# A change to a kernel

A Trainium2 kernel in raw Bass. Each change is traced through the code before it is run; then its result is given, and at the end why.

## The inputs

From the reference program:

~~~python
D_MODEL = 1024
BATCH = 1
SEQ = 256
DEPTH = 2
BRANCH_WIDTH = 512
N_BRANCHES = 3
SWA_Q_HEADS = 8
SWA_KV_HEADS = 2
SWA_GROUP = SWA_Q_HEADS // SWA_KV_HEADS
SWA_HEAD_DIM = BRANCH_WIDTH // SWA_Q_HEADS
WINDOW = 128
N_BUCKETS = 32
MAX_DISTANCE = 128
CONV_CHANNELS = BRANCH_WIDTH
CONV_WIDTH = 31
MLA_HEADS = 8
MLA_Q_RANK = 256
MLA_KV_RANK = 128
MLA_NOPE_DIM = 64
MLA_ROPE_DIM = 32
MLA_V_DIM = BRANCH_WIDTH // MLA_HEADS
ROPE_THETA = 10000.0
Q_BLOCK = 128
D_FF = 4 * D_MODEL
EPS = 1e-6
NEG_INF = -1e30
IN_SPLIT_SIZES = (
    SWA_Q_HEADS * SWA_HEAD_DIM,
    SWA_KV_HEADS * SWA_HEAD_DIM,
    SWA_KV_HEADS * SWA_HEAD_DIM,
    2 * CONV_CHANNELS,
    MLA_Q_RANK,
    MLA_KV_RANK,
    MLA_ROPE_DIM,
    N_BRANCHES * D_MODEL,
)
IN_COLS = sum(IN_SPLIT_SIZES)
IN_SPLIT_POINTS = tuple(sum(IN_SPLIT_SIZES[: i + 1]) for i in range(len(IN_SPLIT_SIZES) - 1))
GRID_W = 64
CTX_LEN = 256
RET_HEADS = 4
RET_DK = 128
RET_DV = 128
RET_CHUNK = 128
NA_HEADS = 8
def setup_inputs(seed=0):
    out = dict(first_inputs(seed))
    for name, value in second_inputs(seed + 1).items():
        if name != "x":
            out[name + "_2"] = value
    return out
def setup_inputs(seed=0):
    import zlib
    import numpy as np
    out = dict(_drawn_inputs(seed))
    spreads = {}
    factors = {'swa_sinks': 7.705,
     'g_q_norm': 8.0,
     'g_kv_norm': 4.817,
     'b_dw': 2.871,
     'b_conv_ln': 5.753,
     'ctx_2': 3.421,
     'b_mod_2': 5.042,
     'ab_log_decay_2': 28.64,
     'ab_rpb_2': 64.0,
     'pool_scale_2': 5.812,
     'moe_b_r1_2': 40.706,
     'moe_b_r2_2': 46.406}
    for name, (base, spread) in spreads.items():
        noise = np.random.default_rng([zlib.crc32(name.encode()), seed]).standard_normal(out[name].shape)
        drawn = base * np.exp(spread * noise) if base else spread * noise
        out[name] = jnp.asarray(drawn.astype(out[name].dtype))
    for name, factor in factors.items():
        out[name] = (out[name] * factor).astype(out[name].dtype)
    return out
~~~

## The kernel

This version passes the check below. Parts that the changes do not touch are left out, as marked.

~~~python
from contextlib import ExitStack
import numpy as np
# ... lines 3 to 8 stand in the diff
AX = mybir.AxisListType
P = 128
T = 256
D = 1024
KT = D // P
LAYERS = 2
HEADS = 8
HD = 64
EPS = 1e-6
LN_EPS = 1e-5
# ... lines 19 to 25 left out
EXPERTS, GROUPS, PER_GROUP = 32, 4, 8
RET = 4
GRID = 64
POOL_SIZES = (2, 4, 8, 16)
CW = 4096
RING = 4
MLP_CHUNKS = 16
# ... lines 33 to 36 left out
def layer_order():
# ... lines 38 to 43 left out
    order += [("branch", 0), ("mod", 10), ("branch", 1), ("mod", 11), ("branch", 2), ("out", 0), ("out", 1)]
    return order + [("mlp", c) for c in range(MLP_CHUNKS)]
# ... lines 46 to 60 left out
def chunk_mlp(layer):
    return chunk_of(layer, "mlp")
# ... lines 63 to 69 left out
PARAM, N_PARAM = columns([
    ("g_final", KT), ("g_mix", 2 * KT), ("g_mlp", 2 * KT), ("g_q", 2 * 2), ("g_kv", 2),
# ... lines 72 to 88 left out
def shape_constants():
# ... lines 90 to 133 left out
    for g, w in enumerate(POOL_SIZES):
        lo, hi = np.clip(t - w // 2, 0, T), np.clip(t + w - w // 2, 0, T)
        counts[:, g] = 1.0 / (hi - lo)
    return c, c2, counts.reshape(P, 4 * T)
class Signals:
# ... lines 139 to 142 left out
    def sem(self, kind):
        if kind not in self.sems:
            self.sems[kind] = self.stack.enter_context(self.nc.semaphore(kind))
        return self.sems[kind]
    def give(self, ins, kind, *key):
        assert self.owner.setdefault(kind, self.engine) == self.engine, f"{kind}: one engine raises a semaphore"
        self.count[kind] = self.count.get(kind, 0) + 1
        if key:
            self.at[(kind, *key)] = (kind, self.count[kind])
        ins.then_inc(self.sem(kind), 1)
        return self.count[kind]
    def note(self, event, kind, value):
        self.at[event] = (kind, value)
    def of(self, *event):
        if self.counted:
            return self.counted[event]
        return self.at.get(event, ("not_counted_yet", 1))
    def wait(self, eng, *event):
        kind, value = self.of(*event)
        eng.wait_ge(self.sem(kind), value)
    def base(self, kind, value=None):
        if value is not None:
            self.count[kind] = value
        return self.count.get(kind, 0)
def two_blocks_kernel(nc, stream, experts, tokens, ctx_tokens, params, consts, consts2, pool_counts, positions,
                      na_bias, out, counted):
    stack = ExitStack()
    with stack:
# ... lines 171 to 183 stand in the diff
        con = sb("con", [P, N_CONST])
        pos_i = sb("pos_i", [P, T + 2], I32)
        banks = [stack.enter_context(nc.psum_tensor(f"bank{i}", [P, 512], F32)) for i in range(4)]
        sums = [stack.enter_context(nc.psum_tensor(f"sums{i}", [P, 512], F32)) for i in range(4)]
        def prm(name, i=0, n=1):
            a = PARAM[name][0] + i
            return par[:, a:a + n]
        def cst(name, i=0, n=None):
            a, b = CONST[name]
            return con[:, a + i:(b if n is None else a + i + n)]
        ident, ones = cst("ident"), cst("ones")
        def carve(tensor, spec):
            at, views = 0, {}
            for name, *dims in spec:
                n = int(np.prod(dims))
                v = tensor[:, at:at + n]
                if len(dims) > 1:
                    v = v.rearrange("p (a b) -> p a b", a=dims[0])
                views[name] = v
                at += n
            return views
        A = carve(arena, [("qa", 4, T), ("ka", T), ("va", 2, P), ("cq", 2, T), ("ckv", T), ("qn", 4, T),
                          ("qp", 2, T), ("kn", 4, T), ("kp", T), ("vc", 2, 512),
# ... lines 207 to 212 stand in the diff
        PL = carve(arena, [("pad", 1, T + 16), ("lvl", 2, T + 16), ("z", KT, T), ("counts", 4, T)])
        gates = wide[:, 0:24 * T].rearrange("p (a b) -> p a b", a=24)
        wbias = wide[:, 24 * T:32 * T].rearrange("p (h a b) -> p h a b", h=HEADS, a=2)
        W2 = carve(wide, [("nbias", HEADS, 6 * GRID), ("decay", RET, 384), ("qd", 8, T), ("state", 8, P)])
        M = carve(wide, [("by_token", 2, D), ("gathered", KT, GROUP_OF * SLOTS), ("place", 2, GROUP_OF * SLOTS),
                         ("weighted", 2, GROUP_OF * 2 * SLOTS), ("turned", 512), ("y", 512), ("silu", T), ("hidden", T)])
        weight_of = smax[:, 0, 0:64].rearrange("p (t e) -> p t e", t=2)
        member = smax[:, 0, 64:128].rearrange("p (t e) -> p t e", t=2)
        rank = smax[:, 0, 128:192].rearrange("p (t e) -> p t e", t=2)
        rounds_i = sb("rounds", [P, 2], I32)
        hid = smax
        def flat2(v):
            return v.rearrange("p a b -> p (a b)")
# ... lines 226 to 231 left out
        mod = [sb(f"mod{i}", [P, 48, 2]) for i in range(2)]
        loggam = small[:, 0:8]
        cond = sb("cond", [P, KT, 32])
        block = stack.enter_context(nc.Block())
        fills = {"n": 0, "free": [None] * 4}
        def bank_of(*fill):
            kind_bank = S.of("bank", *fill)
            return banks[kind_bank[1] % 4]
        def open_bank(pe, *fill):
            b = fills["n"] % 4
            last = fills["free"][b]
            if last is not None:
                S.wait(pe, "read", *last)
            S.note(("bank", *fill), "bank", b)
            fills["free"][b] = fill
            fills["n"] += 1
            return banks[b]
# ... lines 249 to 253 left out
        def read(kind, value, *fill):
            S.note(("read", *fill), kind, value)
        @block.sync
        def _(sp):
            S.engine = "sync"
            def load_chunk(n, frees=None):
                if n >= RING:
                    S.wait(sp, "chunk_used", n - RING)
                if n == C_POOL:
                    S.wait(sp, "moe_summed", 0)
                sp.dma_start(ring[:, n % RING, :], stream[n]).then_inc(S.sem(f"slot_landed{n % RING}"), 16)
            def load_experts(i):
                S.wait(sp, "chunk_used", C_POOL - 1 if i == 0 else C_POOL)
                def turn(it, turn_no):
                    for q in range(EXPERT_CHUNKS * GROUP_OF):
# ... lines 269 to 275 left out
                        sp.dma_start(ring[:, q % RING, :], src).then_inc(S.sem(f"moe{i}_landed{q % RING}"), 16)
                turn(0, 0)
                with sp.Fori(1, TURNS) as g:
# ... lines 279 to 281 left out
                with sp.If(more > 0):
                    with sp.Fori(0, more) as rnd:
                        with sp.Fori(0, TURNS) as g:
# ... lines 285 to 289 left out
            while n < N_CHUNKS:
                mlp = [l for l in range(LAYERS) if n == chunk_mlp(l) + RING]
                if n == C_POOL:
                    load_experts(0)
                if mlp:
                    kind, done = S.of("mlp_done_base", mlp[0])
                    with sp.Fori(0, MLP_CHUNKS // 4 - 1) as i:
                        for j in range(4):
                            sp.wait_ge(S.sem("mlp_chunk_done"), i * 4 + (done + j + 1))
                            src = stream[bass.ds(i * 4 + (n + j), 1), :, :].rearrange("a p c -> p (a c)")
                            sp.dma_start(ring[:, (n + j) % RING, :], src)\
                              .then_inc(S.sem(f"slot_landed{(n + j) % RING}"), 16)
                    n += MLP_CHUNKS - RING
# ... lines 303 to 310 left out
        def _(pool):
# ... lines 312 to 318 left out
            S.wait(pool, "x_added", 1, "mlp")
            pool.dma_start(B["con2"], consts2).then_inc(S.sem("consts2_landed"), 16)
            pool.dma_start(W2["nbias"], na_bias).then_inc(S.sem("na_bias_landed"), 16)
            S.wait(pool, "x_normed", "final")
            pool.dma_start(scratch[:, :, :], ctx_tokens).then_inc(S.sem("ctx_landed"), 16)
# ... lines 324 to 328 left out
        def _(pe):
            S.engine = "tensor"
            def chunk(n):
                pe.wait_ge(S.sem(f"slot_landed{n % RING}"), 16 * (n // RING + 1))
# ... lines 333 to 335 left out
            def product(dst, terms, first=True):
                for i, (a, b) in enumerate(terms):
                    mm = pe.matmul(dst, a, b, start=(first and i == 0), stop=(i == len(terms) - 1))
                return mm
            def over_features(src, tiles, *fill, halves=1, squares_of=None):
                bank = open_bank(pe, *fill)
                if squares_of:
                    for k in range(0, tiles[0], 2):
                        S.wait(pe, "squares", *squares_of, k // 2)
# ... lines 345 to 377 left out
            def latent_up(l):
# ... lines 379 to 384 left out
                for i in range(2):
                    bank = open_bank(pe, "qn", l, i)
                    for j in range(2):
                        c = (2 * i + j) * P
                        mm = product(bank[:, j * T:(j + 1) * T], [(wq[:, k, c:c + P], cq[:, k, :]) for k in range(2)])
                    filled(mm, "qn", l, i)
                for i in range(2):
                    bank = open_bank(pe, "qp", l, i)
                    for j in range(2):
                        c = 512 + 256 * j + i * P
                        mm = product(bank[:, j * T:(j + 1) * T], [(wq[:, k, c:c + P], cq[:, k, :]) for k in range(2)])
                    filled(mm, "qp", l, i)
                for i in range(2):
                    bank = open_bank(pe, "kn", l, i)
                    for j in range(2):
                        c = (2 * i + j) * P
                        mm = product(bank[:, j * T:(j + 1) * T], [(wkv[:, c:c + P], ckv)])
                    filled(mm, "kn", l, i)
                for t in range(2):
                    bank = open_bank(pe, "vc", l, t)
                    mm = product(bank[:, :], [(ckv[:, t * P:(t + 1) * P], wkv[:, 512:1024])])
                    filled(mm, "vc", l, t)
                used_with(n, *S.at[("filled", "vc", l, 1)])
            def scores(l, u):
# ... lines 409 to 423 left out
                for t, (c0, c1, nk) in enumerate([(0, P, P), (P, 3 * P, T)]):
                    mm = product(bank[:, c0:c1], [(q[:, t * P:(t + 1) * P], k[:, 0:nk]) for q, k in pairs])
                filled(mm, "s", l, u)
            def turn(l, u):
                S.wait(pe, "probs", l, u)
                bank = open_bank(pe, "t", l, u)
                for i in range(3):
                    mm = transposed(bank[:, i * P:(i + 1) * P], smax[:, u % 4, i * P:(i + 1) * P])
                filled(mm, "t", l, u)
            state = {}
            def weigh(l, u):
# ... lines 435 to 439 left out
                pT = smax[:, 4 + u % 2, :]
                product(bank[a:a + HD, 0:P], [(v[:, 0, c:c + HD], pT[:, 0:P])])
                mm = product(bank[a:a + HD, P:T], [(v[:, 0, c:c + HD], pT[:, P:T]), (v[:, 1, c:c + HD], pT[:, T:3 * P])])
# ... lines 443 to 446 left out
            def branch(l, n, y):
                c = chunk_of(l, "branch", BRANCH_ORDER.index(n))
                w = chunk(c).rearrange("p (k c) -> p k c", k=4)
                for i in range(4):
                    bank = open_bank(pe, "branch", l, n, i)
                    for j in range(2):
                        m = (2 * i + j) * P
                        mm = product(bank[:, j * T:(j + 1) * T], [(w[:, k, m:m + P], y[:, k, :]) for k in range(4)])
                    filled(mm, "branch", l, n, i)
                used_with(c, *S.at[("filled", "branch", l, n, 3)])
            def to_model(src, chunk_at, wait_for, *fill):
                for i in range(4):
# ... lines 459 to 465 left out
                    for j in range(2):
                        c = (column_pair_from + j) * P
                        mm = product(bank[:, j * T:(j + 1) * T], [(w[:, k, c:c + P], src(k)) for k in range(KT)])
                    filled(mm, *fill, i)
                    used_with(n, *S.at[("filled", *fill, i)])
            def zero_sums(*read_by):
                if read_by:
                    S.wait(pe, *read_by)
                zero = S_zero
# ... lines 475 to 485 stand in the diff
                        S.wait(pe, "read", *fills["free"][b])
            def mlp(l):
                n0 = chunk_mlp(l)
                banks_free()
# ... lines 490 to 510 stand in the diff
                    for j in range(1, 4):
                        up(i, j)
                        down(i, j - 1)
                    down(i, 3)
                S.base("filled", fb + MLP_CHUNKS)
                S.base("mlp_chunk_done", db + MLP_CHUNKS)
                for c in range(MLP_CHUNKS):
                    used_with(n0 + c, "mlp_chunk_done", db + c + 1)
                fills["n"] = 0
                for b in range(4):
                    fills["free"][b] = ("mlp_last", l, b)
                    S.note(("read", "mlp_last", l, b), "mlp_hidden", rb + MLP_CHUNKS - 3 + b)
                S.note(("mlp_summed", l), "mlp_chunk_done", db + MLP_CHUNKS)
            def mod_site(l, c):
                if c < MOD_CHUNKS:
# ... lines 526 to 529 left out
                    elif l:
                        S.wait(pe, "x_added", l - 1, "mlp")
                    else:
                        S.wait(pe, "cond_ready", 0)
                    for k in range(KT):
                        g = 32 * (k % 4)
                        mm = pe.matmul(sums[c % 2][g:g + 32, :], cond[:, k, :], w[:, k, :], start=(k < 4), stop=(k >= 4))
                    S.give(mm, "mod_product", l, c)
                    used_with(n, *S.at[("mod_product", l, c)])
                if c:
# ... lines 540 to 542 left out
                    for t in range(4):
                        mm = pe.matmul(sums[2][:, 2 * t:2 * t + 2], A["mod_rows"][:, (c - 1) % 2, t * P:(t + 1) * P], cst("sum4"),
                                       start=True, stop=True)
                    S.give(mm, "mod_turned", l, c - 1)
            def block_1(l):
                rms_sum(("mix", l))
                S.wait(pe, "h_ready", "mix", l)
# ... lines 550 to 552 left out
                over_features(lambda j, k: smax[:, 3 + j, k * T:(k + 1) * T], [2, 1], "sum", "latent", l, halves=2)
# ... lines 554 to 568 left out
                branch(l, 0, A["ya"])
                mod_site(l, 10)
                S.wait(pe, "conv_done", l)
                over_features(lambda j, k: A["conv"][:, k, :], [CT], "sum", "conv", l)
                branch(l, 2, A["yc"])
                mod_site(l, 11)
                over_features(lambda j, k: scratch[:, k, :], [CT], "sum2", "conv", l, squares_of=("conv", l))
                S.wait(pe, "y_ready", "conv", l)
                branch(l, 1, A["conv"])
                to_model(lambda k: h[:, k, :], lambda half: chunk_of(l, "out", half), [("mixed", l)], "out", l)
                mod_site(l, MOD_CHUNKS)
                rms_sum(("mlp", l))
# ... lines 581 to 583 left out
                S.wait(pe, "h_ready", "mlp", l)
                mlp(l)
            for l in range(LAYERS):
                block_1(l)
            rms_sum(("final",))
            def feature_cols(n, src, name):
                w = chunk(n).rearrange("p (k c) -> p k c", k=KT)
                for i in range(2):
                    bank = open_bank(pe, name, i)
                    for j in range(2):
                        c = (2 * i + j) * P
                        mm = product(bank[:, j * T:(j + 1) * T], [(w[:, k, c:c + P], src[:, k, :]) for k in range(KT)])
                    filled(mm, name, i)
                    used_with(n, *S.at[("filled", name, i)])
            def token_rows(n, src, name):
                w = chunk(n).rearrange("p (k c) -> p k c", k=KT)
                for t in range(2):
                    bank = open_bank(pe, name, t)
                    mm = product(bank[:, :], [(src[:, k, t * P:(t + 1) * P], w[:, k, :]) for k in range(KT)])
                    filled(mm, name, t)
                    used_with(n, *S.at[("filled", name, t)])
            S.wait(pe, "h_ready", "mod", 0, 0)
# ... lines 606 to 655 left out
            for what, src in (("sum", lambda hd: B["rkc"].rearrange("p a (b t) -> p (a b) t", b=2)[:, hd, :]),
                              ("sum2", lambda hd: scratch[:, hd, :])):
                for i in range(2):
                    if what == "sum":
                        S.wait(pe, "retained", i)
                    else:
                        S.wait(pe, "squares", "head", i)
# ... lines 663 to 708 left out
            def moe(i):
                S.wait(pe, "h_ready", "mod", i, 1)
# ... lines 711 to 731 left out
                def give(ins, kind):
                    ins.then_inc(S.sem(f"moe{i}_{kind}"), 1)
# ... lines 734 to 765 left out
                def down(it, e):
# ... lines 767 to 812 left out
        def _(act):
# ... lines 814 to 816 left out
            def root(tag, n=T):
                S.wait(act, "variance", *tag)
# ... lines 819 to 823 left out
            def first_steps():
# ... lines 825 to 832 left out
                act.activation(A["sin"], scratch[:, 0, :], ACT.Sin)
                S.give(act.activation(A["cos"], scratch[:, 1, :], ACT.Sin, bias=float(np.pi / 2)), "rope_tables", 0)
            def copy_mod(l, c):
                bank = sums[c % 2]
# ... lines 837 to 839 left out
                elif l:
                    S.wait(act, "x_added", l - 1, "mlp")
                S.give(act.activation(A["mod_rows"][:, c % 2, :], bank[:, :], ACT.Copy), "mod_copied", l, c)
            def softmax_exps(l, u):
                S.wait(act, "row_max", l, u)
                st = u % 4 * 8
                act.activation(smax[:, u % 4, 0:P], smax[:, u % 4, 0:P], ACT.Exp,
                               bias=small[:, 48 + st:49 + st], accum_out=small[:, 50 + st:51 + st])
                ins = act.activation(smax[:, u % 4, P:3 * P], smax[:, u % 4, P:3 * P], ACT.Exp,
                                     bias=small[:, 49 + st:50 + st], accum_out=small[:, 51 + st:52 + st])
                if u >= HEADS:
                    s = prm("sinks", l * HEADS + sink_of(u))
# ... lines 852 to 855 left out
            def turned(l, u, n):
# ... lines 857 to 859 left out
                ins = act.activation(smax[:, 4 + u % 2, 0:n], bank[:, 0:n], ACT.Copy)
# ... lines 861 to 865 left out
            def tanh_gates(l, pair):
                g = pair - 10
                bank = take(act, "in", l, pair)
                dst = gates[:, 2 * g:2 * g + 2, :].rearrange("p a b -> p (a b)")
                ins = act.activation(dst, bank[:, :], ACT.Tanh, scale=0.5)
                read("gates_ready", S.give(ins, "gates_ready", l, pair), "in", l, pair)
            def block_1(l):
# ... lines 873 to 879 left out
                act.activation(A["ka"], bank[:, 0:T], ACT.Copy)
                ins = act.activation(A["va"].rearrange("p a b -> p (a b)"), bank[:, T:2 * T], ACT.Copy)
                read("window_keys", S.give(ins, "window_keys", l), "in", l, 2)
                bank = take(act, "in", l, 3)
                act.activation(A["cq"].rearrange("p a b -> p (a b)"), bank[:, :], ACT.Copy)
                done(act.activation(smax[:, 3, :], bank[:, :], ACT.Square), "in", l, 3)
                bank = take(act, "in", l, 4)
                act.activation(A["ckv"], bank[:, 0:T], ACT.Copy)
                ins = act.activation(smax[:, 4, 0:T], bank[:, 0:T], ACT.Square)
# ... lines 889 to 913 left out
                    if 2 <= u < 2 * HEADS + 2:
                        turned(l, u - 2, 3 * P)
                    if u >= 4 and u % 2 == 0:
                        attended(l, (u - 4) // 2)
                copy_mod(l, 10)
                copy_mod(l, 11)
                root(("conv", l))
                for j in range(CT):
                    S.wait(act, "conv_normed", l, j)
                    ins = act.activation(A["conv"][:, j, :], scratch[:, j, :], ACT.Silu,
# ... lines 924 to 937 stand in the diff
                copy_out(y[:, pair % 4, :], lambda b: b[:, 0:T], kind,
                         ("window", l) if pair == 7 else (l, pair), ("y", l, pair))
            def stat_glu(j):
                return smax[:, 0, (j % 2) * T:(j % 2 + 1) * T]
            for l in range(LAYERS):
                block_1(l)
            root(("final",))
            S.wait(act, "loggam", 0)
            act.wait_ge(S.sem("consts2_landed"), 16)
            for hd in range(RET):
# ... lines 948 to 960 left out
            def keep(name, tiles=2, scale=None):
                for i in range(tiles):
                    t = B[name]
                    n = t.shape[1] // 2
                    dst = t[:, n * i:n * i + n, :].rearrange("p a b -> p (a b)")
                    copy_out(dst, lambda b: b[:, :], "projected", (name, i), (name, i), scale)
# ... lines 967 to 985 left out
            for i in range(2):
                S.wait(act, "variance", "head", i)
                S.give(act.activation(smax[:, 2 + i, :], smax[:, 2 + i, :], ACT.Sqrt), "root", "head", i)
            for u in range(16 + 3):
                if u < 16:
                    S.wait(act, "row_max", "na", u)
                    st = u % 4 * 8
                    ins = act.activation(smax[:, u % 4, :], smax[:, u % 4, :], ACT.Exp,
# ... lines 994 to 997 left out
                if u >= 3 and (u - 3) % 4 == 3:
                    pair = (u - 3) // 4
                    S.wait(act, "filled", "y", "na", pair)
                    ins = act.activation(B["yn"][:, pair, :], sums[pair][:, 0:T], ACT.Copy)
                    if pair == 3:
                        S.give(ins, "y_ready", "na")
            def moe(i):
# ... lines 1005 to 1012 left out
                with act.Fori(0, rounds_of(act, i)) as rnd:
                    with act.Fori(0, TURNS) as g:
                        it = rnd * TURNS + g
                        for j in range(4):
                            act.wait_ge(S.sem(f"moe{i}_gather_done"), it * 4 + (j + 1))
                            act.activation(flat2(M["gathered"][:, 2 * j:2 * j + 2, :]), banks[3 - j][:, :], ACT.Copy)\
                               .then_inc(S.sem(f"moe{i}_gather_kept"), 1)
                        for e in range(GROUP_OF):
                            act.wait_ge(S.sem(f"moe{i}_up_done"), it * 4 + (e + 3))
                            act.activation(M["silu"], banks[0][:, 0:T], ACT.Silu).then_inc(S.sem(f"moe{i}_silued"), 1)
                            act.wait_ge(S.sem(f"moe{i}_turn_done"), it * 4 + (e + 1))
                            act.activation(M["turned"], banks[1][:, :], ACT.Copy).then_inc(S.sem(f"moe{i}_turned"), 1)
# ... lines 1025 to 1031 left out
        def _(dve):
# ... lines 1033 to 1041 left out
            def flat(v):
                return v.rearrange("p a b -> p (a b)")
            def squares(src, tag, tiles=KT):
                for k in range(0, tiles, 2):
                    v = flat(src[:, k:k + 2, :])
                    S.give(dve.tensor_tensor(flat(scratch[:, k:k + 2, :]), v, v, ALU.mult), "squares", *tag, k // 2)
            def variance(tag, n, eps, fill, col=0):
                bank = take(dve, *fill)
                ins = dve.tensor_scalar(stat[:, 0, 0:T], bank[:, 0:T], 1.0 / n, eps, ALU.mult, ALU.add)
                read("variance", S.give(ins, "variance", *tag), *fill)
            def inverse_root(tag, n=T):
                S.wait(dve, "root", *tag)
                link(dve.reciprocal(stat[:, 1, 0:n], stat[:, 1, 0:n]))
            def rms(tag, gain, dst, kind, last_read=None):
                squares(x, tag)
                variance(tag, D, EPS, ("sum", *tag))
                inverse_root(tag)
                dve.wait_ge(S.sem("params_landed"), 16)
                for k in range(KT):
                    ins = dve.scalar_tensor_tensor(out=dst[:, k, :], in0=x[:, k, :], scalar=prm(*gain(k)),
                                                   in1=stat[:, 1, 0:T], op0=ALU.mult, op1=ALU.mult)
                S.give(ins, kind, *tag)
# ... lines 1064 to 1203 left out
            def mix_in(l, n, first, last):
                for i in range(4):
                    bank = take(dve, "branch", l, n, i)
                    S.wait(dve, "gates_ready", l, 21)
                    g = flat(gates[:, 8 * n + 2 * i:8 * n + 2 * i + 2, :])
                    dst = flat(h[:, 2 * i:2 * i + 2, :])
                    if first:
                        done(dve.scalar_tensor_tensor(out=dst, in0=g, scalar=1.0, in1=bank[:, :], op0=ALU.add, op1=ALU.mult),
                             "branch", l, n, i)
                    else:
                        tmp = smax[:, 2 * (i % 2), :]
                        m = S.give(dve.scalar_tensor_tensor(out=tmp, in0=g, scalar=1.0, in1=bank[:, :], op0=ALU.add,
                                                            op1=ALU.mult), "dve_read")
                        read("dve_read", m, "branch", l, n, i)
                        dve.wait_ge(S.sem("dve_read"), m)
                        ins = dve.tensor_tensor(dst, dst, tmp, ALU.add)
                        if last and i == 3:
                            S.give(ins, "mixed", l)
            def centre(tag, src, tiles, n, fill):
# ... lines 1223 to 1229 left out
                squares(src, tag, tiles)
            def keep_mod(l, c):
                S.wait(dve, "mod_turned", l, c)
                b = prm("b_mod", 48 * l + 4 * c, 4).unsqueeze(2).to_broadcast([P, 4, 2])
                v = sums[2][:, 0:8].rearrange("p (t c) -> p t c", c=2)
                S.give(dve.tensor_tensor(mod[l][:, 4 * c:4 * c + 4, :], v, b, ALU.add), "mod_kept", l, c)
            def block_1(l):
                rms(("mix", l), lambda k: ("g_mix", l * KT + k), h, "h_ready")
# ... lines 1238 to 1240 left out
                link(dve.tensor_scalar(A["halfw"], prm("w_dw", l * CT * TAPS, CT * TAPS), 0.5, None, ALU.mult))
# ... lines 1242 to 1246 left out
                for j in range(CT):
                    bank = take(dve, "in", l, 6 + j)
                    S.wait(dve, "glu_tanh", l, j)
                    ins = dve.scalar_tensor_tensor(out=A["u"][:, j, 30:], in0=smax[:, 0, (j % 2) * T:(j % 2 + 1) * T],
# ... lines 1251 to 1255 left out
                bank = take(dve, "sum", "latent", l)
                dve.tensor_scalar(stat[:, 0, 0:T], bank[:, 0:T], 1.0 / QR, EPS, ALU.mult, ALU.add)
                ins = dve.tensor_scalar(stat[:, 0, T:2 * T], bank[:, T:2 * T], 1.0 / KVR, EPS, ALU.mult, ALU.add)
                read("variance", S.give(ins, "variance", "latent", l), "sum", "latent", l)
                inverse_root(("latent", l), 512)
                for k in range(2):
                    dve.scalar_tensor_tensor(out=A["cq"][:, k, :], in0=A["cq"][:, k, :], scalar=prm("g_q", 2 * l + k),
                                             in1=stat[:, 1, 0:T], op0=ALU.mult, op1=ALU.mult)
                ins = dve.scalar_tensor_tensor(out=A["ckv"], in0=A["ckv"], scalar=prm("g_kv", l),
                                               in1=stat[:, 1, T:2 * T], op0=ALU.mult, op1=ALU.mult)
# ... lines 1266 to 1286 left out
                centre(("conv", l), A["conv"], CT, 512, ("sum", "conv", l))
                keep_mod(l, 9)
                mix_in(l, 2, False, False)
                variance(("conv", l), 512, EPS, ("sum2", "conv", l))
                inverse_root(("conv", l))
                for j in range(CT):
                    ins = dve.tensor_tensor(scratch[:, j, :], A["conv"][:, j, :], stat[:, 1, 0:T], ALU.mult)
                    S.give(ins, "conv_normed", l, j)
                keep_mod(l, 10)
                mix_in(l, 1, False, True)
                for i in range(4):
                    bank = take(dve, "out", l, i)
                    dst = flat(x[:, 2 * i:2 * i + 2, :])
                    ins = dve.scalar_tensor_tensor(out=dst, in0=bank[:, :], scalar=0.5, in1=dst, op0=ALU.mult, op1=ALU.add)
                    n = S.give(ins, "x_added", l, "out", i)
# ... lines 1302 to 1315 stand in the diff
                    dst = flat(x[:, 2 * b:2 * b + 2, :])
                    ins = dve.tensor_tensor(dst, dst, sums[b][:, :], ALU.add)
                give_link(ins, "x_added", l, "mlp")
            for l in range(LAYERS):
                block_1(l)
            def modv(i, j, k, c=0):
                return mod[i][:, 8 * j + k, c:c + 1]
            def modulate(dst, src, i, shift, scale, c=0):
                for k in range(KT):
                    ins = dve.tensor_scalar(dst[:, k, :], src[:, k, :], modv(i, scale, k, c), modv(i, shift, k, c),
# ... lines 1326 to 1331 left out
            rms(("final",), lambda k: ("g_final", k), x, "x_normed")
            S.wait(dve, "x_normed", "final")
            S.give(modulate(h, x, 0, 0, 1), "h_ready", "mod", 0, 0)
            dve.wait_ge(S.sem("ctx_landed"), 16)
            S.give(modulate(scratch, scratch, 0, 0, 1, 1), "ctx_modulated", 0)
# ... lines 1337 to 1350 left out
            for which in ("rk", "rq"):
                for i in range(2):
# ... lines 1353 to 1356 left out
                    tmp = smax[:, 5, :].rearrange("p (a b) -> p a b", a=2)
# ... lines 1358 to 1363 left out
            for d in range(2):
                for hd in range(RET):
# ... lines 1366 to 1369 left out
                    kd = smax[:, u % 6, 0:2 * P].rearrange("p (t c) -> p t c", t=2)
# ... lines 1371 to 1381 left out
            for hd in range(RET):
                bank = take(dve, "att", hd)
                at = smax[:, 2 + hd, :]
# ... lines 1385 to 1388 left out
            for i in range(2):
                bank = take(dve, "sum", "head", i)
                v = flat(o[:, 2 * i:2 * i + 2, :])
                ins = dve.scalar_tensor_tensor(out=v, in0=bank[:, :], scalar=-1.0 / P, in1=v, op0=ALU.mult, op1=ALU.add)
                m = S.give(ins, "dve_read")
                read("dve_read", m, "sum", "head", i)
                dve.wait_ge(S.sem("dve_read"), m)
                S.give(dve.tensor_tensor(flat(scratch[:, 2 * i:2 * i + 2, :]), v, v, ALU.mult), "squares", "head", i)
            for i in range(2):
                bank = take(dve, "sum2", "head", i)
                ins = dve.tensor_scalar(smax[:, 2 + i, :], bank[:, :], 1.0 / P, LN_EPS, ALU.mult, ALU.add)
                read("variance", S.give(ins, "variance", "head", i), "sum2", "head", i)
            for i in range(2):
                S.wait(dve, "root", "head", i)
                v, r = flat(o[:, 2 * i:2 * i + 2, :]), smax[:, 2 + i, :]
# ... lines 1404 to 1406 left out
                g = flat(B["rg"][:, 2 * i:2 * i + 2, :])
# ... lines 1408 to 1537 left out
            def moe(i):
# ... lines 1539 to 1541 left out
                with dve.Fori(0, rounds_of(dve, i)) as rnd:
                    with dve.Fori(0, TURNS) as g:
# ... lines 1544 to 1557 left out
                        for e in range(GROUP_OF):
                            dve.wait_ge(S.sem(f"moe{i}_silued"), it * 4 + (e + 1))
                            dve.tensor_tensor(M["hidden"], banks[0][:, T:2 * T], M["silu"], ALU.mult)\
                               .then_inc(S.sem(f"moe{i}_hidden"), 1)
                            dve.wait_ge(S.sem(f"moe{i}_down_done"), it * 4 + (e + 3))
                            dve.tensor_copy(M["y"], banks[2][:, :]).then_inc(S.sem(f"moe{i}_y_kept"), 1)
# ... lines 1564 to 1574 left out
            for k in range(KT):
# ... lines 1576 to 1578 left out
                lo, hi = 0, T + 16
                for level in range(g + 1):
# ... lines 1581 to 1583 left out
                    lo, hi = lo + left, hi - right
# ... lines 1585 to 1606 left out
def pack_weights(a):
# ... lines 1608 to 1612 left out
    for l in range(LAYERS):
# ... lines 1614 to 1643 left out
        up, down = by_partition(a["w_up"][l]), by_partition(a["w_down"][l])
# ... lines 1645 to 1660 left out
def pack_experts(a):
    out = np.empty((2, EXPERTS, EXPERT_CHUNKS, P, CW), np.float32)
    up = out[:, :, 0:2].reshape(2, EXPERTS, 2, P, 4, 2, 2, 256)
# ... lines 1664 to 1689 left out
def pack_neighbour_bias(rpb):
    out = np.zeros((P, HEADS, 6, GRID), np.float32)
    for p in range(P):
        half, qc = p // GRID, p % GRID
        lo, hi = max(0, qc - 15), min(GRID, qc + 16)
# ... lines 1695 to 1714 left out
    ins = {}
    for name, (shape, dtype) in shapes.items():
        ins[name] = nc.dram_tensor(f"in_{name}", shape, mybir.dt.from_np(dtype), kind="ExternalInput").ap()
# ... lines 1718 to 1727 left out
        ins, out = program(nc, shapes)
# ... lines 1729 to 1732 left out
~~~

## The check

Each version is built for the chip and then run in the instruction-level simulator with its race detector on. The run must end, and the outputs must be finite and agree with the reference within bounds. A version can fail by a data race, a semaphore race, a deadlock, NaN or inf, wrong values, a read of memory that it has not written, or a refusal by the build. The simulator fills memory that was never written with NaN and refuses most reads of bytes that still belong to an earlier tile.

## Change 1, to the kernel above

~~~diff
--- before.py
+++ after.py
@@ -3,6 +3,7 @@
 import concourse.bass as bass
 from concourse import mybir
 F32 = mybir.dt.float32
+F32R = mybir.dt.float32r
 I32 = mybir.dt.int32
 ALU = mybir.AluOpType
 ACT = mybir.ActivationFunctionType
@@ -171,13 +172,17 @@
         def sb(name, shape, dt=F32):
             return stack.enter_context(nc.sbuf_tensor(name, shape, dt))
         S = Signals(nc, stack, counted)
-        ring = sb("ring", [P, RING, CW])
+        shared = {"ring": [P, RING, CW], "h": [P, KT, T], "scratch": [P, KT, T], "arena": [P, 14464], "smax": [P, 6, 512]}
+        with ExitStack() as first_names:
+            whole = {n: first_names.enter_context(nc.sbuf_tensor(n, v, F32)) for n, v in shared.items()}
+        split = {n: sb(f"{n}_split", v, F32R) for n, v in shared.items()}
+        ring = whole["ring"]
         x = sb("x", [P, KT, T])
-        h = sb("h", [P, KT, T])
-        scratch = sb("scratch", [P, KT, T])
+        h = whole["h"]
+        scratch = whole["scratch"]
         wide = sb("wide", [P, 8192])
-        arena = sb("arena", [P, 14464])
-        smax = sb("smax", [P, 6, 512])
+        arena = whole["arena"]
+        smax = whole["smax"]
         stat = sb("stat", [P, 2, 512])
         small = sb("small", [P, 384])
         par = sb("par", [P, N_PARAM])
@@ -207,6 +212,8 @@
                           ("conv", CT, T), ("ya", 4, T), ("yc", 4, T), ("u", CT, 30 + T), ("cos", T), ("sin", T),
                           ("away", 2, P), ("halfw", CT * TAPS), ("delta", N_BUCKETS * HEADS), ("pk", T),
                           ("mod_rows", 2, 512)])
+        HI = carve(arena, [("up", 2, CW // 2), ("down", 2, CW // 2)])
+        HI_R = carve(split["arena"], [("up", 2, CW // 2), ("down", 2, CW // 2)])
         B = carve(arena, [("rq", 4, T), ("rk", 4, T), ("rv", 2, 512), ("nq", 4, T), ("nk", 4, T),
                           ("nv", 2, 512), ("rg", 4, T), ("rkc", 2, 512), ("rvc", 2, 512), ("nkc", 4, T),
                           ("nvc", 2, 512), ("yn", 4, T), ("con2", N_CONST2)])
@@ -475,11 +482,6 @@
                 for b in range(4):
                     pe.matmul(sums[b][:, :], zero, con[:, 0:512], start=True, stop=False, skip_group_check=True)
             S_zero = small[:, 256:384]
-            def sum_tile(f, kt_w, hidden, last=None):
-                for m in range(KT):
-                    mm = pe.matmul(sums[m // 2][:, (m % 2) * T:(m % 2 + 1) * T], kt_w[:, m * P:(m + 1) * P], hidden,
-                                   start=False, stop=False, skip_group_check=True)
-                return mm
             def banks_free():
                 for b in range(4):
                     if fills["free"][b] is not None:
@@ -490,21 +492,35 @@
                 fb, rb, db = S.base("filled"), S.of("mlp_hidden_base", l)[1], S.base("mlp_chunk_done")
                 S.note(("mlp_filled_base", l), "filled", fb)
                 S.note(("mlp_done_base", l), "mlp_chunk_done", db)
+                lb = S.of("mlp_low_base", l)[1]
+                def three(dst, w_hi, w_lo, v_hi, v_lo, start, stop):
+                    pe.matmul(dst, w_hi, v_hi, start=start, stop=False, skip_group_check=True)
+                    pe.matmul(dst, w_hi, v_lo, start=False, stop=False, skip_group_check=True)
+                    return pe.matmul(dst, w_lo, v_hi, start=False, stop=stop, skip_group_check=True)
                 def up(i, j):
                     slot = (n0 + j) % RING
-                    pe.wait_ge(S.sem(f"slot_landed{slot}"), i * 16 + 16 * ((n0 + j) // RING + 1))
+                    pe.wait_ge(S.sem("mlp_low"), i * 8 + (lb + 2 * j + 1))
                     pe.wait_ge(S.sem("mlp_hidden"), i * 4 + (rb + j - 3))
-                    w = ring[:, slot, 0:2048].rearrange("p (k c) -> p k c", k=KT)
+                    lo = split["ring"][:, slot, 0:2048].rearrange("p (k c) -> p k c", k=KT)
+                    hi = HI_R["up"][:, j % 2, :].rearrange("p (k c) -> p k c", k=KT)
                     for f in range(2):
-                        mm = product(banks[j][:, f * T:(f + 1) * T],
-                                     [(w[:, k, f * P:(f + 1) * P], h[:, k, :]) for k in range(KT)])
+                        for k in range(KT):
+                            c = slice(f * P, (f + 1) * P)
+                            mm = three(banks[j][:, f * T:(f + 1) * T], hi[:, k, c], lo[:, k, c],
+                                       split["h"][:, k, :], split["scratch"][:, k, :], k == 0, k == KT - 1)
                     mm.then_inc(S.sem("filled"), 1)
                 def down(i, j):
                     slot = (n0 + j) % RING
+                    pe.wait_ge(S.sem("mlp_low"), i * 8 + (lb + 2 * j + 2))
                     pe.wait_ge(S.sem("mlp_hidden"), i * 4 + (rb + j + 1))
-                    w = ring[:, slot, 2048:4096].rearrange("p (f c) -> p f c", f=2)
+                    lo = split["ring"][:, slot, 2048:4096].rearrange("p (f c) -> p f c", f=2)
+                    hi = HI_R["down"][:, j % 2, :].rearrange("p (f c) -> p f c", f=2)
                     for f in range(2):
-                        mm = sum_tile(f, w[:, f, :], hid[:, 2 + j, f * T:(f + 1) * T])
+                        v = slice(f * T, (f + 1) * T)
+                        for m in range(KT):
+                            c = slice(m * P, (m + 1) * P)
+                            mm = three(sums[m // 2][:, (m % 2) * T:(m % 2 + 1) * T], hi[:, f, c], lo[:, f, c],
+                                       split["smax"][:, 2 + j % 2, v], split["smax"][:, 4 + j % 2, v], False, False)
                     mm.then_inc(S.sem("mlp_chunk_done"), 1)
                 with pe.Fori(0, MLP_CHUNKS // 4) as i:
                     up(i, 0)
@@ -924,14 +940,41 @@
                                          scale=prm("g_conv", l * CT + j), bias=prm("b_conv", l * CT + j))
                 S.give(ins, "y_ready", "conv", l)
                 root(("mlp", l))
+                for i in range(4):
+                    S.wait(act, "h_whole", l, i)
+                    S.give(act.activation(flat2(split["h"][:, 2 * i:2 * i + 2, :]), flat2(scratch[:, 2 * i:2 * i + 2, :]), ACT.Copy),
+                           "h_high", l, i)
+                n0 = chunk_mlp(l)
                 fb, hb, rb = S.of("mlp_filled_base", l)[1], S.of("mlp_hidden_base", l)[1], S.base("relued")
+                db, wb = S.of("mlp_done_base", l)[1], S.base("mlp_high")
                 S.note(("relued_base", l), "relued", rb)
-                with act.Fori(0, MLP_CHUNKS // 4) as i:
+                S.note(("mlp_high_base", l), "mlp_high", wb)
+                def high(i, j, part):
+                    slot = (n0 + j) % RING
+                    act.wait_ge(S.sem(f"slot_landed{slot}"), i * 16 + 16 * ((n0 + j) // RING + 1))
+                    if part == 0 and j >= 2 or not isinstance(i, int) or i:
+                        act.wait_ge(S.sem("filled" if part == 0 else "mlp_chunk_done"),
+                                    i * 4 + ((fb if part == 0 else db) + j - 1))
+                    act.activation(HI_R[("up", "down")[part]][:, j % 2, :], ring[:, slot, 2048 * part:2048 * part + 2048],
+                                   ACT.Copy).then_inc(S.sem("mlp_high"), 1)
+                def step(i, last=False):
                     for j in range(4):
+                        final = last and j == 3
+                        if not final:
+                            high(i, j + 1, 0)
                         act.wait_ge(S.sem("filled"), i * 4 + (fb + j + 1))
                         act.wait_ge(S.sem("mlp_hidden"), i * 4 + (hb + j - 1))
                         act.activation(hid[:, j % 2, :], banks[j][:, :], ACT.Relu).then_inc(S.sem("relued"), 1)
+                        if not final:
+                            high(i, j + 1, 1)
+                S.wait(act, "filled", "branch", l, 1, 3)
+                high(0, 0, 0)
+                high(0, 0, 1)
+                with act.Fori(0, MLP_CHUNKS // 4 - 1) as i:
+                    step(i)
+                step(MLP_CHUNKS // 4 - 1, last=True)
                 S.base("relued", rb + MLP_CHUNKS)
+                S.base("mlp_high", wb + 2 * MLP_CHUNKS)
             def attended(l, pair):
                 y = A["yc"] if pair < 4 else A["ya"]
                 kind = "y_ready" if pair == 7 else "y_kept"
@@ -1302,14 +1345,53 @@
                     read("x_added", n, "out", l, i)
                 keep_mod(l, 11)
                 dve.wait_ge(S.sem("x_added"), n)
-                rms(("mlp", l), lambda k: ("g_mlp", l * KT + k), h, "h_ready")
+                tag = ("mlp", l)
+                squares(x, tag)
+                variance(tag, D, EPS, ("sum", *tag))
+                inverse_root(tag)
+                for k in range(KT):
+                    ins = dve.scalar_tensor_tensor(out=scratch[:, k, :], in0=x[:, k, :], scalar=prm("g_mlp", l * KT + k),
+                                                   in1=stat[:, 1, 0:T], op0=ALU.mult, op1=ALU.mult)
+                    if k % 2 == 1:
+                        S.give(ins, "h_whole", l, k // 2)
+                for i in range(4):
+                    S.wait(dve, "h_high", l, i)
+                    v = flat(scratch[:, 2 * i:2 * i + 2, :])
+                    ins = dve.tensor_tensor(flat(split["scratch"][:, 2 * i:2 * i + 2, :]), v, flat(h[:, 2 * i:2 * i + 2, :]), ALU.subtract)
+                S.give(ins, "h_ready", *tag)
+                n0 = chunk_mlp(l)
                 rb, hb = S.of("relued_base", l)[1], S.base("mlp_hidden")
+                wb, lb = S.of("mlp_high_base", l)[1], S.base("mlp_low")
                 S.note(("mlp_hidden_base", l), "mlp_hidden", hb)
-                with dve.Fori(0, MLP_CHUNKS // 4) as i:
+                S.note(("mlp_low_base", l), "mlp_low", lb)
+                sb_ = S.base("mlp_square")
+                def low(i, j, part):
+                    slot = (n0 + j) % RING
+                    dve.wait_ge(S.sem("mlp_high"), i * 8 + (wb + 2 * j + part + 1))
+                    v = ring[:, slot, 2048 * part:2048 * part + 2048]
+                    dve.tensor_tensor(split["ring"][:, slot, 2048 * part:2048 * part + 2048], v, HI[("up", "down")[part]][:, j % 2, :], ALU.subtract)\
+                       .then_inc(S.sem("mlp_low"), 1)
+                def step(i, last=False):
                     for j in range(4):
+                        final = last and j == 3
+                        if not final:
+                            low(i, j + 1, 0)
+                        v, hi = hid[:, j % 2, :], hid[:, 2 + j % 2, :]
                         dve.wait_ge(S.sem("relued"), i * 4 + (rb + j + 1))
-                        dve.tensor_tensor(hid[:, 2 + j, :], hid[:, j % 2, :], hid[:, j % 2, :], ALU.mult)\
-                           .then_inc(S.sem("mlp_hidden"), 1)
+                        dve.tensor_tensor(v, v, v, ALU.mult).then_inc(S.sem("mlp_square"), 1)
+                        dve.wait_ge(S.sem("mlp_square"), i * 8 + (sb_ + 2 * j + 1))
+                        dve.tensor_copy(split["smax"][:, 2 + j % 2, :], v).then_inc(S.sem("mlp_square"), 1)
+                        dve.wait_ge(S.sem("mlp_square"), i * 8 + (sb_ + 2 * j + 2))
+                        dve.tensor_tensor(split["smax"][:, 4 + j % 2, :], v, hi, ALU.subtract).then_inc(S.sem("mlp_hidden"), 1)
+                        if not final:
+                            low(i, j + 1, 1)
+                low(0, 0, 0)
+                low(0, 0, 1)
+                with dve.Fori(0, MLP_CHUNKS // 4 - 1) as i:
+                    step(i)
+                step(MLP_CHUNKS // 4 - 1, last=True)
+                S.base("mlp_low", lb + 2 * MLP_CHUNKS)
+                S.base("mlp_square", sb_ + 2 * MLP_CHUNKS)
                 S.base("mlp_hidden", hb + MLP_CHUNKS)
                 S.wait(dve, "mlp_summed", l)
                 for b in range(4):
~~~

### Trace

1. Hunks in order.
   - `F32R` is named.
   - `ring`, `h`, `scratch`, `arena` and `smax` are allocated in an inner `ExitStack`, released, and allocated again as `*_split` in F32R.
   - `HI` and `HI_R` are carved over arena columns 0 to 8191.
   - `sum_tile` is removed.
   - PE `mlp` uses `three` and waits on `mlp_low`; smax slots become `2 + j % 2` and `4 + j % 2`.
   - ACT gains `h_high`, `high` (semaphore `mlp_high`) and a split last trip.
   - DVE writes the normed x into `scratch`, subtracts, and gains `low` (`mlp_low`) and `mlp_square`.

2. Aliasing. The five tensors are allocated first, in dict order, released, and allocated again with the same shapes in the same order, before `x`. Under a stack allocator each pair shares its address, and 4-byte elements keep the sizes equal, so no space grows. Were the addresses different, `HI` reads would see bytes written elsewhere. The printed release before reallocation exists to make them coincide, and nothing is allocated between.

3. Who writes each F32R operand of the matmuls? `split["h"]`: the ACT copy. `split["scratch"]`, `split["ring"]`, `split["smax"]`: DVE subtracts and a copy. `HI_R`: ACT copies. Every operand is written under its F32R name, and both sides of each matmul are F32R. The F32 names read `HI`, `h` and `hi` only as subtract inputs, after writers at the same addresses.

4. Does `HI` destroy live arena data? Offsets: qa 0, ka 1024, va 1280, cq 1536, ckv 2048, qn 2304, qp 3328, kn 3840, kp 4864, vc 5120, conv 6144, ya 7168 to 8191, yc 8192. `HI` is 2*2048 + 2*2048 = 8192 columns, so it ends exactly where `yc` starts. `u`, `cos`, `sin`, `away`, `delta`, `mod_rows` lie above. The regions below are per-layer values that the code recomputes. ACT waits `"filled", "branch", l, 1, 3` before the first `high`, the last PE read of `conv`; the DVE read of `conv` precedes `conv_normed`, which ACT already waited on.

5. `h` and `scratch`. DVE reads the sum bank through `variance`, so PE has finished reading the squares in `scratch`. `h_whole` is raised at k = 1, 3, 5, 7, four per layer, matching `S.wait(act, "h_whole", l, i)`. ACT writes `h` after DVE took all "out" banks, so `to_model` is done with it. DVE waits `h_high` before the in-place subtract; `h_ready` then covers both engines for PE. Closed.

6. Counts of `mlp_high`: order (0,0),(0,1),(1,0),(1,1),... gives `2j+part+1`, which is the DVE wait. `mlp_low` follows the same order; `up` waits `lb+2j+1`, `down` `lb+2j+2`. Trips: two in the prologue, 8 in each of three loop trips, 6 in the last: 32, matching the base `2 * MLP_CHUNKS`. `mlp_square` has two per chunk with `i*8`: 32 too.

7. Reuse of `HI` halves. `high(i, j+1, 0)` waits `filled >= 4i+fb+j`, meaning up of chunk j-1 is done, the last user of that half; that `up` itself waited for the `low` read. Part 1 waits `mlp_chunk_done >= 4i+db+j`, so down of chunk j-1 is done. At i = 0, j = 0 both values equal the base. In the last trip i = 3 is a nonzero int, so the waits stay. The prologue skips them, covered by step 4.

8. Are smax slots 2 to 5 safe with half the depth? DVE writes slot `2 + j%2` after `relued` j+1. ACT reached relu j only after `high(.., j, 1)`, whose wait needs down of chunk j-2. That orders the overwrite. For j = 0 of a later trip, `high(i, 4, 1)` needs `4i+db+3`, down of j = 2 of the previous trip, the right one. Slots 0 and 1: relu j waits `mlp_hidden` of chunk j-2, raised by the final subtract. The square, copy and subtract are separated by `mlp_square` waits, so the same-engine read-after-write that the Trainium skill's VectorE page warns of is covered.

9. Ring. `low` subtracts in place after ACT has read. The next DMA into a slot waits `mlp_chunk_done`, and `down` waited both lows. ACT now takes the `slot_landed` wait: for j = 4 the value is `16i+16*((n0+4)//4+1)`, the next landing, and the following landing cannot start before that chunk's `down`.

10. Deadlock? At j = 3, `high(i,4,0)` needs slot n0, hence down of j = 0, which PE issues after `up(i,1)`. That needs low (1,0) from DVE step 0 and hidden 0. DVE step 3 first needs `high(i,4,0)`, and `up(i,3)` was enabled in step 2. `high(i,j+1,1)` needs down(j-1), which PE issues after `up(i,j)`; its low came in DVE step j-1, before ACT gets there. `down(i,3)` needs low (3,1) of step 2 and hidden 3, after the landing. No cycle.

11. PSUM. `three` starts at k = 0 for each half f. The second start clears bits of the whole bank, as the Trainium skill's PSUM page states, but half 0 is already finished and its data stays. `sums` begin with the zero matmul at start and accumulate afterwards; each start is still on its own bank.

12. Numbers. hi·hi + hi·lo + lo·hi drops only lo·lo, and hi is what the F32 name reads back, so the residue is consistent. `sum_tile` may have callers in left-out lines (the expert `down`); the printed lines show only the removed call.

13. Weighing. Every overwrite and count closes. The riskiest new access is the DVE write of `split["smax"][:, 2 + j % 2]`, closed by the `mlp_chunk_done` wait in `high` ahead of relu. What remains open is the two-name allocation and unseen uses of `sum_tile`. The forecast is a pass.

Verdict before the run: it passes the check (chance of passing: 80 in 100).

### Result

The version read memory that it had not written, or went out of bounds.

~~~text
RuntimeError: Attempt to read data for sbuf tensor h (id: 7) accessed memory that's potentially conflicting with
  - h_split (line 173, 
~~~

## Trying a fix

The message refuses a read under the name `h` (id 7) because `h_split`, allocated through the `return` of `sb` at line 173, conflicts with it; the rest is cut. ACT writes those bytes with `split["h"]`, raises `h_high`, and DVE then reads `flat(h[...])` in the residue subtract. The order is right, but the bytes now belong to `h_split`. The `h` operand of that subtract sets it off. Two later reads have the same slip: `low` reads `HI` over `arena` after ACT wrote `HI_R`, and `step` reads `hid[:, 2 + j % 2, :]` after `tensor_copy` wrote `split["smax"]`. A repair has to read each high part under the name that wrote it. Changing the writers instead would take away the F32R operands of the matmuls.

~~~diff
--- before.py
+++ after.py
@@ -213,5 +213,4 @@
                           ("away", 2, P), ("halfw", CT * TAPS), ("delta", N_BUCKETS * HEADS), ("pk", T),
                           ("mod_rows", 2, 512)])
-        HI = carve(arena, [("up", 2, CW // 2), ("down", 2, CW // 2)])
         HI_R = carve(split["arena"], [("up", 2, CW // 2), ("down", 2, CW // 2)])
         B = carve(arena, [("rq", 4, T), ("rk", 4, T), ("rv", 2, 512), ("nq", 4, T), ("nk", 4, T),
@@ -1358,5 +1357,5 @@
                     S.wait(dve, "h_high", l, i)
                     v = flat(scratch[:, 2 * i:2 * i + 2, :])
-                    ins = dve.tensor_tensor(flat(split["scratch"][:, 2 * i:2 * i + 2, :]), v, flat(h[:, 2 * i:2 * i + 2, :]), ALU.subtract)
+                    ins = dve.tensor_tensor(flat(split["scratch"][:, 2 * i:2 * i + 2, :]), v, flat(split["h"][:, 2 * i:2 * i + 2, :]), ALU.subtract)
                 S.give(ins, "h_ready", *tag)
                 n0 = chunk_mlp(l)
@@ -1370,5 +1369,5 @@
                     dve.wait_ge(S.sem("mlp_high"), i * 8 + (wb + 2 * j + part + 1))
                     v = ring[:, slot, 2048 * part:2048 * part + 2048]
-                    dve.tensor_tensor(split["ring"][:, slot, 2048 * part:2048 * part + 2048], v, HI[("up", "down")[part]][:, j % 2, :], ALU.subtract)\
+                    dve.tensor_tensor(split["ring"][:, slot, 2048 * part:2048 * part + 2048], v, HI_R[("up", "down")[part]][:, j % 2, :], ALU.subtract)\
                        .then_inc(S.sem("mlp_low"), 1)
                 def step(i, last=False):
@@ -1377,5 +1376,5 @@
                         if not final:
                             low(i, j + 1, 0)
-                        v, hi = hid[:, j % 2, :], hid[:, 2 + j % 2, :]
+                        v, hi = hid[:, j % 2, :], split["smax"][:, 2 + j % 2, :]
                         dve.wait_ge(S.sem("relued"), i * 4 + (rb + j + 1))
                         dve.tensor_tensor(v, v, v, ALU.mult).then_inc(S.sem("mlp_square"), 1)
~~~

All three high parts are now read under their writer's name, at the same addresses and behind the same waits, so no count or space total moves. The remaining F32 reads of shared bytes follow F32 writes. The new risk is a subtract with one F32 and one F32R input, which the build might refuse. A second fault could also show after the first MLP, where left-out lines may read `arena` bytes that `HI_R` overwrote. A pass is more likely than not. Chance of passing: 77 in 100.

The patched version passed the check.

The run confirms that all three reads, under the names that wrote the bytes, pass, and that the build takes a subtract with one F32 and one F32R input; the patched version was not run on a chip. The patch only quiets the check: addresses, waits and order are as before, and nothing is given up. No run tested the `HI_R` and `smax` hunks alone. "The remaining F32 reads of shared bytes follow F32 writes" partly guessed at left-out lines.

## Why change 1 failed

The deciding rule is the check's, printed with it: most reads of bytes that still belong to an earlier tile are refused, whatever wait stands before them. Before the change each of these buffers had one name, so writer and reader always agreed. By the code, the `h_high` wait already orders the pair over the same bytes, so the objection is the checker's alone; neither version was run on a chip.

The trace in hindsight. Step 3 went wrong. It found the very reads, "The F32 names read `HI`, `h` and `hi` only as subtract inputs, after writers at the same addresses", and closed them on address equality. It did not ask under which name the bytes were last written. The check's own sentence on bytes that still belong to an earlier tile, put against `split["h"]` on the ACT line and `h[...]` on the DVE line, points to the refusal before the run.

Step 2 is right that the addresses coincide, and the patched version keeps that overlap; what it did not ask is what the simulator does with a read under the other name. Step 5 closed the read of `h` on the `h_high` wait alone, and step 12 rested on "hi is what the F32 name reads back", which is the read that the simulator refuses. Step 13 then named the `split["smax"]` write as the riskiest access instead of these reads. Its open item about `sum_tile` was not a fault: the patch does not put `sum_tile` back, and the patched version passed.

The counts in steps 6 to 9 and the arena offsets in step 4 hold on recount.

To carry over. When a change gives one stretch of SBUF two tensor names, list for every read the name of the last write to those bytes; in this simulator most reads under the other name are refused, even with the right wait in place.
